# A change to a kernel

A Trainium2 kernel in raw Bass. Each change is traced through the code before it is run; then its result is given, and at the end why.

## The inputs

From the reference program:

~~~python
D_MODEL = 1024
BATCH = 1
SEQ = 256
DEPTH = 1
DEC_BATCH = 1
DEC_SEQ = 1024
PAST_LEN = 128
N_META = 16
RWKV_HEADS = 8
RWKV_HEAD_DIM = 64
RWKV_WIDTH = RWKV_HEADS * RWKV_HEAD_DIM
DIFF_HEADS = 4
DIFF_QK_DIM = 64
DIFF_V_DIM = 2 * DIFF_QK_DIM
DIFF_WIDTH = DIFF_HEADS * DIFF_V_DIM
MIX_WIDTH = RWKV_WIDTH + DIFF_WIDTH
DIFF_QK_WIDTH = DIFF_HEADS * 2 * DIFF_QK_DIM
IN_WIDTH = 3 * RWKV_WIDTH + 2 * DIFF_QK_WIDTH + DIFF_WIDTH
DECAY_LORA = 64
AAA_LORA = 64
GATE_LORA = 160
CONV_WIDTH = 3
ROPE_THETA = 500000.0
ROPE_DIMS = DIFF_QK_DIM // 4
D_FF = -(-8 * D_MODEL // (3 * 256)) * 256
Q_BLOCK = 128
NORM_EPS = 1e-6
GN_EPS = 64e-5
DECAY_SCALE = math.exp(-0.5)
kernel_name = "hymba_rwkv7_diffattn_encoder"
~~~

The reference program's inputs, by name, type and shape:

~~~text
x_prompt: float32 [1, 256, 1024]
x_sample: float32 [1, 1024, 1024]
meta_tokens: float32 [16, 1024]
ln1_g: float32 [1, 1024]
w_in: float32 [1, 1024, 3072]
conv_rkv: float32 [1, 3, 1536]
mix_w: float32 [1, 2, 1024]
mix_a: float32 [1, 2, 1024]
mix_g: float32 [1, 1024]
decay_w0: float32 [1, 2, 512]
decay_w1: float32 [1, 2, 1024, 64]
decay_w2: float32 [1, 2, 64, 512]
aaa_a0: float32 [1, 2, 512]
aaa_a1: float32 [1, 2, 1024, 64]
aaa_a2: float32 [1, 2, 64, 512]
gate_g1: float32 [1, 1024, 160]
gate_g2: float32 [1, 160, 512]
k_k: float32 [1, 512]
k_a: float32 [1, 512]
r_k: float32 [1, 8, 64]
lnx_g: float32 [1, 512]
lnx_b: float32 [1, 512]
q_norm_g: float32 [1, 64]
k_norm_g: float32 [1, 64]
diff_lambdas: float32 [1, 4, 64]
subln_g: float32 [1, 128]
w_out: float32 [1, 1024, 1024]
ln2_g: float32 [1, 1024]
w_gate: float32 [1, 1024, 2816]
w_up: float32 [1, 1024, 2816]
w_down: float32 [1, 2816, 1024]
~~~

## The kernel

This version passes the check below. Parts that the changes do not touch are left out, as marked.

~~~python
import math
from contextlib import ExitStack
import numpy as np
import concourse.bass as bass
from concourse import mybir
from concourse.alu_op_type import AluOpType as ALU
F32 = mybir.dt.float32
F32R = mybir.dt.float32r
ACT = mybir.ActivationFunctionType
AX_X = mybir.AxisListType.X
ds = bass.ds
P = 128
# ... lines 13 to 15 left out
TOK = LEN_A + LEN_B
KT = D // P
CUTS = (0, 512, 1024, TOK)
# ... lines 19 to 21 left out
CH = 64
CH_A, CH_B = -(-LEN_A // CH), -(-LEN_B // CH)
CHUNKS = CH_A + CH_B
PAD_B = CH_A * CH
PTOK = CHUNKS * CH
TT = -(-TOK // P)
RW = 512
FT = RW // P
HEADS = 4
HD = 64
FF = 2816
FFT = FF // P
GL = 160
DECAY = math.exp(-0.5)
LAMBDA_INIT = 0.8 - 0.6 * math.exp(-0.3 * 0)
BLK = 32
GS = 4
# ... lines 39 to 52 left out
def shape_constants():
# ... lines 54 to 62 left out
    for d in range(2):
        before = s[:, None] < t[None, :] if d == 0 else s[:, None] > t[None, :]
        same = s[:, None] == t[None, :]
# ... lines 66 to 88 left out
    wide = {"cos": cos, "sin": sin, "first": first.reshape(P, PTOK), "keep": keep.reshape(P, 2 * CHUNKS)}
    return out, wide
SMALL, WIDE = shape_constants()
SCOLS, _at = {}, 0
for _name, _a in SMALL.items():
    SCOLS[_name] = (_at, _a.shape[1])
    _at += _a.shape[1]
NSMALL = _at
# ... lines 97 to 99 left out
class Ctx(ExitStack):
# ... lines 101 to 103 left out
    def sb(self, name, shape, dtype=F32):
        return self.enter_context(self.nc.sbuf_tensor(f"{self.stage}_{name}", list(shape), dtype))
    def ps(self, name, shape=(P, 512)):
        return self.enter_context(self.nc.psum_tensor(f"{self.stage}_{name}", list(shape), F32))
    def sem(self, name):
        self.sems.append(self.nc.alloc_semaphore(name=f"{self.stage}_{name}"))
        return self.sems[-1]
# ... lines 111 to 115 left out
        for sem in self.sems:
            eng.sem_inc(sem, PRIMED)
class Chain:
    def __init__(self, eng, sem, base=0):
        self.eng, self.sem, self.base, self.n = eng, sem, base, 0
# ... lines 121 to 124 left out
def wide(ap, axis, shape):
    return ap.unsqueeze(axis).to_broadcast(list(shape))
# ... lines 127 to 130 left out
        last = nc.tensor.matmul(out[:, w * head.shape[1]:(w + 1) * head.shape[1]], squares[:, w * P:(w + 1) * P], head,
                                start=True, stop=True)
# ... lines 133 to 136 left out
        last = nc.tensor.matmul(out[:, w * P:w * P + tn], values[:, w * P:(w + 1) * P], ident[:, 0:tn],
                                start=True, stop=True)
# ... lines 139 to 146 left out
def norm_in(nc, g):
    with Ctx(nc, "n1") as c:
# ... lines 149 to 160 left out
        with nc.Block() as block:
            @block.sync
            def _(sp):
                c.prime(sp)
                for lo, hi, sem in GROUPS:
# ... lines 166 to 170 left out
            def _(act):
# ... lines 172 to 177 left out
                nc.scalar.copy(xn[:, 0:1], ss[:, 0:1]).then_inc(squared, 1)
                act.wait_ge(squared, PRIMED + 2)
                nc.scalar.activation(rms[:, :], rstd[:, :], ACT.Sqrt).then_inc(rooted, 1)
                with act.Fori(0, TT) as i:
                    act.wait_ge(taken, PRIMED + i + 1)
                    nc.scalar.copy(g.nh[:, :, ds(i * P, P)], g.nT[:, :, ds(i * P, P)]).then_inc(high, 1)
# ... lines 184 to 224 left out
def project(nc, g):
    MT = 3072 // P
    CONV = 3 * FT
    with Ctx(nc, "pj") as c:
# ... lines 229 to 243 left out
        with nc.Block() as block:
# ... lines 245 to 270 left out
            def _(pe):
                with pe.Fori(0, STEPS) as i:
                    for s in range(2):
                        pe.wait_ge(cut_rest[s], PRIMED + i + 1)
                        for n in range(TN):
                            pe.wait_ge(copied[s], PRIMED + TN * i)
                            for k in range(KT):
                                cols = slice(CUTS[n], CUTS[n + 1])
# ... lines 279 to 283 left out
            def _(act):
                def cut_weights(i, s):
                    act.wait_ge(w_in[s], PRIMED + 16 * i + 16)
                    act.wait_ge(done[s], PRIMED + TN * i)
                    nc.scalar.copy(line(w[s][0]), line(packed[s])).then_inc(cut_high[s], 1)
# ... lines 289 to 333 left out
def lora_in(nc, g):
    CASES = [("mix_w", 0), ("mix_a", 0), ("mix_w", 1), ("mix_a", 1), ("mix_g", 0)]
    ORDER = [4, 0, 1, 2, 3]
    with Ctx(nc, "lo") as c:
# ... lines 338 to 346 left out
        cols = [(0, HD), (HD, HD), (2 * HD, HD), (3 * HD, HD), (4 * HD, GL)]
        c.callback(c.reset)
        with nc.Block() as block:
# ... lines 350 to 364 left out
            def _(dve):
                nT = g.nT
                tile = lambda t, k: t[:, ds(k, 1), 0:TOK].rearrange("p a t -> p (a t)")
                def difference(k):
                    chained = Chain(dve, chain, 2 * k)
                    d, x = tile(delta, k), tile(nT, k)
                    for lo, ln, _p in SEQS:
                        hi = lo + ln
# ... lines 373 to 424 left out
def prep(nc, g):
    with Ctx(nc, "pr") as c:
        slots = lambda name: [c.sb(f"{name}{s}", (P, PTOK)) for s in range(2)]
# ... lines 428 to 432 left out
        q, kk, kds = c.sb("q", (P, PTOK)), c.sb("kk", (P, PTOK)), c.sb("kds", (P, PTOK))
        sg, av, cs, ex, kd = (slots(n) for n in ("sg", "av", "cs", "ex", "kd"))
        e1 = c.sb("e1", (P, PTOK))
        tot = c.sb("tot", (P, 2, CHUNKS))
        st = c.sb("st", (P, 2, 2 * TT))
        sx = [c.sb(f"sx{d}", (P, CHUNKS, 5, CH)) for d in range(2)]
        psa, psb, psq = c.ps("psa", (P, 3 * 512)), c.ps("psb", (P, 3 * 512)), c.ps("psq")
        consts, zeroed = c.sem("consts"), c.sem("zeroed")
# ... lines 441 to 446 left out
        vcopied, ready, chain = c.sem("vcopied"), c.sem("ready"), c.sem("chain")
        par = lambda name, off: cut(g.par_sb, PCOLS[name] + off, 1)
        chunked = lambda t: t[:, :].rearrange("p (c t) -> p c t", t=CH)
        c.callback(c.reset)
        with nc.Block() as block:
            @block.sync
            def _(sp):
                c.prime(sp)
                sp.dma_start(heads[:, :], g.small_of("heads")).then_inc(consts, 16)
                sp.dma_start(head_sum[:, :], g.small_of("head_sum")).then_inc(consts, 16)
                sp.dma_start(ident[:, :], g.small_of("ident")).then_inc(consts, 16)
                sp.dma_start(first[:, :], g.first).then_inc(consts, 16)
                sp.dma_start(keep[:, :, :], g.keep.rearrange("p (d c) -> p d c", d=2)).then_inc(consts, 16)
# ... lines 460 to 470 left out
                for f in range(FT):
                    if f + 1 < FT:
                        load(f + 1)
                    for d in range(2):
                        sp.wait_ge(ready, PRIMED + 2 * f + d + 1)
                        sp.wait_ge(vcopied, PRIMED + 2 * f + d + 1)
                        sp.dma_start(g.sx[d, f], sx[d][:, :, :, :].rearrange("p c x t -> p (c x t)")).then_inc(stored, 16)
# ... lines 478 to 487 left out
            def _(pe):
                def product(ps, lhsT, rhs, sem):
                    for lo in range(0, PTOK, 512):
                        hi = min(lo + 512, PTOK)
# ... lines 492 to 501 left out
                pe.wait_ge(consts, PRIMED + 80)
# ... lines 503 to 523 left out
            def _(act):
# ... lines 525 to 531 left out
                def to_rows(f):
                    act.wait_ge(inverted, PRIMED + f + 1)
                    nc.scalar.copy(q[:, :].rearrange("p (a b) -> p a b", b=HD), by_rows(st[:, 1, :], 2)).then_inc(rows, 1)
# ... lines 535 to 537 left out
                for f in range(FT):
# ... lines 539 to 547 left out
                    for d in range(2):
                        nc.scalar.copy(sx[d][:, :, 4, :], chunked(v[f % 2])).then_inc(vcopied, 1)
                    if ahead:
                        square(f + 1)
                    for d in range(2):
                        act.wait_ge(summed, PRIMED + 2 * f + d + 1)
                        if d:
                            act.wait_ge(ready, PRIMED + 2 * f + 1)
                        nc.scalar.activation(tot[:, d, :], tot[:, d, :], ACT.Exp, scale=-DECAY)
                        nc.scalar.activation(e1[:, :], cs[d][:, :], ACT.Exp, scale=-DECAY).then_inc(exped, 1)
                        nc.scalar.activation(ex[d][:, :], ex[d][:, :], ACT.Exp, scale=-DECAY).then_inc(exped, 1)
                        nc.scalar.activation(cs[d][:, :], cs[d][:, :], ACT.Exp, scale=DECAY).then_inc(exped, 1)
# ... lines 560 to 563 left out
            def _(dve):
# ... lines 565 to 570 left out
                dve.wait_ge(consts, PRIMED + 80)
# ... lines 572 to 574 left out
                for f in range(FT):
                    s = f % 2
                    chained = Chain(dve, chain, f * LINKS)
                    dve.wait_ge(ready, PRIMED + 2 * f)
# ... lines 579 to 583 left out
                    for d in range(2):
                        dve.wait_ge(sig_w, PRIMED + 2 * f + d + 1)
                        dve.wait_ge(sig_a, PRIMED + 2 * f + d + 1)
                        c3 = chunked(cs[d])
                        nc.vector.tensor_scalar(kd[d][:, :], av[d][:, :], -1.0, par("k_a", f), ALU.add, ALU.mult)
                        chained(nc.vector.tensor_tensor_scan(cs[d][:, :], first[:, :], sg[d][:, :], 0.0,
                                                             ALU.mult, ALU.add))
                        nc.vector.tensor_copy(tot[:, d, :].unsqueeze(2), c3[:, :, CH - 1:CH])
                        if d == 0:
                            nc.vector.tensor_tensor(ex[d][:, :], cs[d][:, :], sg[d][:, :], ALU.subtract
                                                    ).then_inc(summed, 1)
                        else:
                            chained(nc.vector.tensor_tensor(chunked(ex[d]), c3[:, :, CH - 1:CH].to_broadcast([P, CHUNKS, CH]),
                                                            c3, ALU.subtract))
                            nc.vector.tensor_tensor(cs[d][:, :], ex[d][:, :], sg[d][:, :], ALU.add
                                                    ).then_inc(summed, 1)
                        last = nc.vector.scalar_tensor_tensor(out=kd[d][:, :], in0=kd[d][:, :], scalar=1.0,
                                                              in1=k[s][:, :], op0=ALU.add, op1=ALU.mult)
                        nc.vector.tensor_tensor(av[d][:, :], kk[:, :], av[d][:, :], ALU.mult)
                    chained(last)
                    dve.wait_ge(stored, PRIMED + 48 * f)
                    chained(nc.vector.tensor_tensor(kds[:, :], kd[0][:, :], kd[1][:, :], ALU.add))
                    nc.vector.scalar_tensor_tensor(out=kds[:, :], in0=r[s][:, :], scalar=par("r_k", f), in1=kds[:, :],
                                                   op0=ALU.mult, op1=ALU.mult).then_inc(scaled_r, 1)
                    for d in range(2):
# ... lines 609 to 619 stand in the diff
                    nc.vector.tensor_tensor(kds[:, :], psb[:, 0:PTOK], v[s][:, :], ALU.mult).then_inc(bonus, 1)
                    assert chained.n == LINKS
def chunk_at(d, n):
    return n if d == 0 else CHUNKS - 1 - n
def turned_about(d, n):
    return d == 1 and n % 2 == 0
HALVES = (slice(0, CH), slice(CH, P))
QUADS = tuple(slice(BLK * q, BLK * (q + 1)) for q in range(P // BLK))
def steps_of(grp):
    return range(grp * GS, min((grp + 1) * GS, CHUNKS))
def solve_in(nc, g):
    VSETS = -(-FT * CHUNKS // UNITS)
    with Ctx(nc, "si") as c:
        ab = [[c.sb(f"ab{d}{s}", (P, GS, FT, 2, CH)) for s in range(2)] for d in range(2)]
        v = c.sb("v", (P, FT, CHUNKS, CH))
        vt = c.sb("vt", (P, FT * CHUNKS, CH))
        same = c.sb("same", (P, CH))
        diag = [c.sb(f"diag{s}", (P, UNITS, BLK)) for s in range(2)]
        below = [c.sb(f"below{s}", (P, UNITS, BLK)) for s in range(2)]
        sets = [c.ps(f"set{s}", (P, 4 * 512)) for s in range(2)]
        ab_loaded = [[c.sem(f"ab_loaded{d}{s}") for s in range(2)] for d in range(2)]
        v_loaded, consts = c.sem("v_loaded"), c.sem("consts")
# ... lines 642 to 649 left out
        with nc.Block() as block:
            @block.sync
            def _(sp):
                sp.dma_start(same[:, :], g.small_of("same")).then_inc(consts, 16)
                for grp in range(NG):
                    if grp >= 2:
                        sp.wait_ge(products, grp - 1)
                    for n in steps_of(grp):
                        for d in range(2):
                            to, sem = ab[d][grp % 2], ab_loaded[d][grp % 2]
                            lo = (chunk_at(d, n) * 5 + 1) * CH
                            rows = [(HALVES[x], HALVES[1 - x]) for x in range(2)] if turned_about(d, n) else [(slice(0, P),) * 2]
                            for here, there in rows:
                                sp.dma_start(to[here, n % GS, :, :, :].rearrange("p f x t -> p f (x t)"),
                                             g.sx[d, :, there, lo:lo + 2 * CH].rearrange("f p x -> p f x")).then_inc(sem, 16)
# ... lines 665 to 678 left out
                sp.dma_start(g.vt_dram, vt[:, :, :].rearrange("p a b -> p (a b)")).then_inc(v_stored, 16)
# ... lines 680 to 683 left out
            def _(pe):
                mm = nc.tensor.matmul
                pe.wait_ge(consts, 16)
                for grp in range(NG):
                    if grp >= 2:
                        pe.wait_ge(below_copied, grp - 1)
                    for d in range(2):
                        pe.wait_ge(ab_loaded[d][grp % 2], loads_until(d, grp))
                    for n in steps_of(grp):
                        for d in range(2):
# ... lines 694 to 700 stand in the diff
                pe.wait_ge(v_loaded, 16 * FT)
                for k in range(VSETS):
                    if k < 2:
                        pe.wait_ge(below_copied, NG - 1 + k)
                    else:
                        pe.wait_ge(v_copied, k - 1)
                    for q in range(k * UNITS, min((k + 1) * UNITS, FT * CHUNKS)):
                        for h in HALVES:
                            last = mm(sets[k % 2][h, q % UNITS * CH:(q % UNITS + 1) * CH], v[h, q // CHUNKS, q % CHUNKS, :],
                                      same[h, :], start=True, stop=True)
                    last.then_inc(v_turned, 1)
            @block.scalar
            def _(act):
                for grp in range(NG):
# ... lines 715 to 720 left out
                    for q, rows in enumerate(QUADS):
                        lo = q % 2 * BLK
                        last = nc.scalar.copy(diag[grp % 2][rows, 0:u, :], got[rows, 0:u, lo:lo + BLK])
                    last.then_inc(diag_copied, 1)
                    for q in (1, 3):
                        last = nc.scalar.copy(below[grp % 2][QUADS[q], 0:u, :], got[QUADS[q], 0:u, 0:BLK])
# ... lines 727 to 737 left out
def substitute(nc, pool, at, inv, tmp, chain):
# ... lines 739 to 744 left out
    for lo in range(0, NG, PAIR):
        grp = slice(lo, lo + PAIR)
        for j in range(BLK - 1):
            rows, cols = BLK - 1 - j, j + 1
# ... lines 749 to 754 left out
def solve_out(nc, g):
    with Ctx(nc, "so") as c:
# ... lines 757 to 767 left out
        with nc.Block() as block:
# ... lines 769 to 799 left out
            def _(pe):
                mm = nc.tensor.matmul
# ... lines 802 to 812 left out
                def second(grp):
# ... lines 814 to 816 left out
                    for u in range(len(steps_of(grp)) * 2 * FT):
                        d = u // FT % 2
                        for h in range(2):
                            q = QUADS[2 * h]
                            one, two = by_row[q, grp, u, :], half[grp % 2][q, u, :]
# ... lines 822 to 831 left out
            def _(act):
                def keep_half(grp):
# ... lines 834 to 837 left out
                    for q in (0, 2):
                        last = nc.scalar.copy(half[grp % 2][QUADS[q], 0:n, :], unit(half_ps[grp % 2][QUADS[q], :], n))
                    last.then_inc(half_copied, 1)
                def keep_whole(grp):
                    k = len(steps_of(grp))
                    act.wait_ge(wholes, grp + 1)
                    for d in range(2):
                        for q in (d, 2 + d):
                            got = unit(whole_ps[grp % 2][QUADS[q], :], k * 2 * FT).rearrange("p (s d f) t -> p s d f t", d=2, f=FT)
                            lo = (1 - d) * BLK
                            last = nc.scalar.copy(est[QUADS[q], grp, 0:k, d, :, lo:lo + BLK], got[:, :, d, :, :])
# ... lines 849 to 852 left out
                        keep_half(grp + 1)
                    keep_whole(grp)
def chunks(nc, g):
    J, W, LAST = FT, FT * CH, CHUNKS - 1
    with Ctx(nc, "ch") as c:
        masks = c.sb("masks", (P, NSMALL))
# ... lines 859 to 880 stand in the diff
        per_load = (16, 48)
        def half_rows(about):
            return [(HALVES[x], HALVES[1 - x]) for x in both] if about else [(slice(0, P),) * 2]
        c.callback(c.reset)
        with nc.Block() as block:
            @block.sync
            def _(sp):
                def load(n):
                    for d in both:
                        if n >= 3:
                            sp.wait_ge(y_ready[d], n - 2)
# ... lines 892 to 903 stand in the diff
                        sp.wait_ge(y_copied[d], n + 1)
                        for here, there in half_rows(turned_about(d, n)):
                            sp.dma_start(g.ydir[d, :, there, lo:lo + CH].rearrange("f p t -> p f t"), ys[d][n % 2][here, :, :]
# ... lines 907 to 914 stand in the diff
                    for f in range(FT):
                        sp.dma_start(v_about[HALVES[x], f, :, :], v_dram[HALVES[1 - x], f, :, 0, :]).then_inc(turned_in, 16)
                load(2)
                for n in range(CHUNKS):
                    if n + 3 < CHUNKS:
                        load(n + 3)
                    store(n)
                for d in both:
                    sp.wait_ge(stored[d][0], (32 if d else 16) * (CHUNKS // 2))
                    sp.wait_ge(stored[d][1], 16 * (CHUNKS // 2))
            @block.gpsimd
            def _(pool):
                for d in both:
                    nc.gpsimd.memset(state[d][0][:, :, :], 0.0).then_inc(zeroed, 1)
            @block.tensor
            def _(pe):
                mm = nc.tensor.matmul
                TILES = ((0, 0), (0, 1), (1, 0), (1, 1))
                def v_of(d, n, x, j):
                    at = chunk_at(d, n)
                    return v_about[HALVES[x], j, at // 2, :] if d and n % 2 else vt[HALVES[x], j, at, :]
# ... lines 936 to 992 stand in the diff
                def u_step(n):
                    for d in both:
                        pe.wait_ge(b_copied[d], n + 1)
                    last = {}
                    for j in range(J):
                        cols = slice(W + j * CH, W + (j + 1) * CH)
                        for x, d in TILES:
                            last[d] = mm(seq_ps[d][HALVES[x ^ d], cols], est_of(d, n, x, j), bst[d][HALVES[x], j, :],
                                         start=True, stop=True)
                    for d in both:
# ... lines 1003 to 1050 stand in the diff
                        with_k(n + 1)
                    u_step(n)
                    if n < LAST:
                        with_b(n + 1)
                        s_step(n)
                    y_step(n)
# ... lines 1057 to 1067 stand in the diff
                def keep_u(d, n):
                    act.wait_ge(u_ready[d], n + 1)
                    copy(flat(ust[d][:, :, :]), seq_ps[d][:, W:2 * W]).then_inc(u_copied[d], 1)
                def keep_y(d, n):
# ... lines 1072 to 1105 stand in the diff
                def keep_u(d, n):
                    dve.wait_ge(u_ready[d], n + 1)
                    nc.vector.tensor_copy(flat(ust[d][:, :, :]), seq_ps[d][:, W:2 * W]).then_inc(u_copied[d], 1)
                def new_state(d, n):
                    about = turned_about(d, n)
                    if n == 0 and about:
                        dve.wait_ge(turned_in, 32 * (FT + 1))
                    decay = e_about[:, :, chunk_at(d, n)] if about else g.etot[:, d, :, chunk_at(d, n)]
# ... lines 1114 to 1133 stand in the diff
    with Ctx(nc, "mo") as c:
        of_tiles = lambda name: [c.sb(f"{name}{f}", (P, PTOK)) for f in range(FT)]
        y0, y1, bon = of_tiles("y0"), of_tiles("y1"), of_tiles("bon")
        sq, rows = c.sb("sq", (P, PTOK)), c.sb("rows", (P, PTOK))
        st = c.sb("st", (P, 2, 2 * TT))
        heads, head_mean, ident = c.sb("heads", (P, P)), c.sb("head_mean", (P, 2)), c.sb("ident", (P, P))
        zero = c.sb("zero", (P, KT, TT * P - TOK))
        hidg, w2 = c.sb("hidg", (P, 2, PTOK)), c.sb("w2", (P, 2, RW))
        psa, psb, psq = c.ps("psa", (P, 3 * 512)), c.ps("psb", (P, 3 * 512)), c.ps("psq")
        consts, gate_in, pads, zeroed, stored = (c.sem(n) for n in ("consts", "gate_in", "pads", "zeroed", "stored"))
# ... lines 1144 to 1150 left out
        with nc.Block() as block:
            @block.sync
            def _(sp):
                c.prime(sp)
                for t, name in ((heads, "heads"), (head_mean, "head_mean"), (ident, "ident")):
                    sp.dma_start(t[:, :], g.small_of(name)).then_inc(consts, 16)
                for f in range(FT):
                    for n, t in enumerate((y0, y1)):
# ... lines 1159 to 1177 left out
            def _(pe):
# ... lines 1179 to 1188 left out
                pe.wait_ge(consts, PRIMED + 48)
# ... lines 1190 to 1249 left out
def attention_in(nc, g):
    with Ctx(nc, "ai") as c:
        two = lambda name: [c.sb(f"{name}{s}", (P, TOK)) for s in range(2)]
# ... lines 1253 to 1262 left out
        consts, zeroed, padded, cosed, sined = (c.sem(n) for n in ("consts", "zeroed", "padded", "cosed", "sined"))
        v_turned, v_copied = c.sem("v_turned"), c.sem("v_copied")
        loaded, v_loaded = [[c.sem(f"{n}{s}") for s in range(2)] for n in ("loaded", "v_loaded")]
        TILES = 2 * HEADS
        with nc.Block() as block:
            @block.sync
            def _(sp):
                c.prime(sp)
                for t, name in ((heads, "head_mean"), (swap, "swap"), (ident, "ident")):
                    sp.dma_start(t[:, :], g.small_of(name)).then_inc(consts, 16)
                sp.dma_start(cos[:, :], g.cos).then_inc(consts, 16)
                sp.dma_start(sin[:, :], g.sin).then_inc(consts, 16)
# ... lines 1275 to 1278 left out
                with sp.Fori(0, HEADS // 2) as i:
                    for s in range(2):
                        if s == 0:
                            sp.wait_ge(normed, PRIMED + TILES)
# ... lines 1283 to 1326 left out
            def _(pe):
                pe.wait_ge(consts, PRIMED + 80)
# ... lines 1329 to 1332 left out
                def tile(i, s, ahead=True):
# ... lines 1334 to 1341 left out
                    for lo in range(0, TOK, 512):
                        hi = min(lo + 512, TOK)
# ... lines 1344 to 1352 left out
                pe.wait_ge(sined, PRIMED + TILES)
                pe.wait_ge(normed, PRIMED + TILES)
# ... lines 1355 to 1363 left out
            def _(dve):
                for s in range(2):
                    nc.vector.memset(sq[s][:, TOK:TT * P], 0.0).then_inc(padded, 1)
                dve.wait_ge(consts, PRIMED + 80)
# ... lines 1368 to 1406 left out
def attention(nc, g):
# ... lines 1408 to 1415 left out
    with Ctx(nc, "at") as c:
# ... lines 1417 to 1427 left out
        consts, chain, lamb = c.sem("consts"), c.sem("chain"), c.sem("lamb")
        two = lambda name: [c.sem(f"{name}0"), c.sem(f"{name}1")]
# ... lines 1430 to 1449 left out
        with nc.Block() as block:
            @block.sync
            def _(sp):
                c.prime(sp)
                sp.dma_start(ident[:, :], g.small_of("ident")).then_inc(consts, 16)
                sp.dma_start(lam[:, :], g.lambdas.partition_broadcast(P)).then_inc(consts, 16)
# ... lines 1456 to 1464 left out
            def _(pe):
                pe.wait_ge(consts, PRIMED + 32)
                mm = nc.tensor.matmul
# ... lines 1468 to 1522 left out
            def _(dve):
                LINKS = 3 * NU
                dve.wait_ge(consts, PRIMED + 32)
# ... lines 1526 to 1580 left out
def attention_out(nc, g):
    with Ctx(nc, "ao") as c:
# ... lines 1583 to 1587 left out
        consts, stored, gained, padded = c.sem("consts"), c.sem("stored"), c.sem("gained"), c.sem("padded")
# ... lines 1589 to 1591 left out
        with nc.Block() as block:
            @block.sync
            def _(sp):
                c.prime(sp)
                sp.dma_start(mean[:, :], g.small_of("mean")).then_inc(consts, 16)
                sp.dma_start(ident[:, :], g.small_of("ident")).then_inc(consts, 16)
# ... lines 1598 to 1617 left out
            def _(pe):
# ... lines 1619 to 1623 left out
                pe.wait_ge(consts, PRIMED + 32)
# ... lines 1625 to 1655 left out
def out_project(nc, g):
    with Ctx(nc, "op") as c:
# ... lines 1658 to 1674 left out
        with nc.Block() as block:
            @block.sync
            def _(sp):
                c.prime(sp)
                def weights_half(b):
                    cols = slice(b * 512, (b + 1) * 512)
# ... lines 1681 to 1779 left out
def ffn_up(nc, g, half):
    wd = HALF_COLS[half]
    cw = wd // 2
    with Ctx(nc, f"fu{half}") as c:
# ... lines 1784 to 1787 left out
        both = lambda name: [c.sem(f"{name}{y}") for y in range(2)]
# ... lines 1789 to 1796 left out
        with nc.Block() as block:
# ... lines 1798 to 1813 left out
            def _(pe):
                pe.wait_ge(n_rest, PRIMED + KT)
                with pe.Fori(0, FFT // 2) as i:
                    for s in range(2):
                        m = 2 * i + s
                        for y in range(2):
                            pe.wait_ge(cut_rest[y], PRIMED + m + 1)
                            pe.wait_ge(multiplied, PRIMED + m - 1)
                            for n in range(2):
                                cols = slice(n * cw, (n + 1) * cw)
# ... lines 1824 to 1828 left out
            def _(act):
                def cut_weights(m, y):
                    act.wait_ge(loaded[y], PRIMED + 16 * m + 16)
                    act.wait_ge(products[y], PRIMED + 2 * m)
                    nc.scalar.copy(line(w[y][0]), line(raw[y])).then_inc(cut_high[y], 1)
                def tile(m, s, ahead=True):
# ... lines 1835 to 1842 left out
                    nc.scalar.copy(row(g.hh, m), gate[:, :]).then_inc(h_high, 1)
# ... lines 1844 to 1847 left out
                for k in range(KT):
                    if half and k % 2 == 0:
                        act.wait_ge(n_loaded[k // 2], PRIMED + 16)
                    nc.scalar.copy(g.nh[:, k, 0:wd], g.n2T[half][:, k, 0:wd]).then_inc(n_high, 1)
# ... lines 1852 to 1887 left out
def ffn_down(nc, g, half):
# ... lines 1889 to 1894 left out
    with Ctx(nc, f"fd{half}") as c:
# ... lines 1896 to 1904 left out
        consts, rows, copied = c.sem("consts"), c.sem("rows"), c.sem("copied")
# ... lines 1906 to 1909 left out
        with nc.Block() as block:
            @block.sync
            def _(sp):
                c.prime(sp)
                sp.dma_start(ident[:, :], g.small_of("ident")).then_inc(consts, 16)
# ... lines 1915 to 1942 left out
            def _(pe):
                pe.wait_ge(consts, PRIMED + 16)
                pe.wait_ge(zeroed, PRIMED + 1)
                def product(i, s):
                    pe.wait_ge(cut_rest[s], PRIMED + i + 1)
                    pe.wait_ge(copied, PRIMED + 4 * i + 2 * s - 2)
                    for n in range(2):
                        cols = slice(n * cw, (n + 1) * cw)
# ... lines 1951 to 1970 left out
            def _(act):
                def cut_weights(i, s):
                    act.wait_ge(loaded[s], PRIMED + 16 * i + 16)
                    act.wait_ge(products[s], PRIMED + 2 * i)
                    nc.scalar.copy(line(w[s][0]), line(raw[s])).then_inc(cut_high[s], 1)
                def copy_out(i, s):
                    act.wait_ge(turned, PRIMED + 2 * i + s)
                    for n in range(2):
                        act.wait_ge(products[s], PRIMED + 2 * i + n + 1)
                        nc.scalar.copy(yT[:, n * cw:(n + 1) * cw], acc[s][n][:, 0:cw]).then_inc(copied, 1)
# ... lines 1981 to 2029 left out
        lo, wd = SCOLS[name]
# ... lines 2031 to 2034 left out
    g.sx = scratch("sx", (2, FT, P, CHUNKS * 5 * CH))
# ... lines 2036 to 2038 left out
    g.vt_dram = scratch("vt", (P, FT * CHUNKS * CH))
# ... lines 2040 to 2063 left out
                    g.vt, g.oT = kept.sb("vt", (P, HEADS, len(VTILES), P)), kept.sb("oT", (P, HEADS, TOK))
# ... lines 2065 to 2125 left out
~~~

## The check

Each version is built for the chip and then run in the instruction-level simulator with its race detector on. The run must end, and the outputs must be finite and agree with the reference within bounds. A version can fail by a data race, a semaphore race, a deadlock, NaN or inf, wrong values, a read of memory that it has not written, or a refusal by the build. The simulator fills memory that was never written with NaN and refuses most reads of bytes that still belong to an earlier tile. The race detector takes semaphore waits and drains, with what follows from them, as order. Queue order serves between TensorE's matmuls and transposes, except in the row-tile case below; on another engine it does not order a compute instruction's write after an earlier compute instruction's read, whatever the distance. It also counts as data races, when nothing orders them, two engines on one PSUM bank and 32-partition quadrant, reads included; two matmuls from different row tiles of one tiling mode into one bank and quadrant; and two Pool instructions in which different Q7 cores both read or both write the same 16 partitions, the cores being counted from each operand's start partition. A wait on an engine's compute instruction covers its earlier compute instructions. Most reads of SBUF or PSUM bytes last written under another tensor's name are refused, padding included.

## Change 1, to the kernel above

~~~diff
--- before.py
+++ after.py
@@ -609,11 +609,11 @@
                         dve.wait_ge(exped, PRIMED + 6 * f + 3 * d + 3)
                         o = lambda x: sx[d][:, :, x, :]
                         nc.vector.tensor_tensor(g.etot[:, d, f, :], tot[:, d, :], keep[:, d, :], ALU.mult)
-                        nc.vector.tensor_tensor(o(0), chunked(r[s]), chunked(e1), ALU.mult)
-                        nc.vector.scalar_tensor_tensor(out=o(1), in0=chunked(kk), scalar=-1.0, in1=chunked(ex[d]),
+                        nc.vector.tensor_tensor(o(3), chunked(r[s]), chunked(e1), ALU.mult)
+                        nc.vector.scalar_tensor_tensor(out=o(2), in0=chunked(kk), scalar=-1.0, in1=chunked(ex[d]),
                                                        op0=ALU.mult, op1=ALU.mult)
-                        nc.vector.tensor_tensor(o(2), chunked(av[d]), chunked(cs[d]), ALU.mult)
-                        nc.vector.tensor_tensor(o(3), chunked(kd[d]), chunked(cs[d]), ALU.mult).then_inc(ready, 1)
+                        nc.vector.tensor_tensor(o(1), chunked(av[d]), chunked(cs[d]), ALU.mult)
+                        nc.vector.tensor_tensor(o(0), chunked(kd[d]), chunked(cs[d]), ALU.mult).then_inc(ready, 1)
                         if f + 1 < FT:
                             (floor, invert)[d](f + 1)
                     dve.wait_ge(products, PRIMED + 5 * f + 5)
@@ -694,7 +694,7 @@
                             for f in range(FT):
                                 at = ((n % GS * 2 + d) * FT + f) * CH
                                 for h in HALVES:
-                                    a, b = (ab[d][grp % 2][h, n % GS, f, x, :] for x in range(2))
+                                    b, a = (ab[d][grp % 2][h, n % GS, f, x, :] for x in range(2))
                                     left, right = (a, b) if d == 0 else (b, a)
                                     last = mm(sets[grp % 2][h, at:at + CH], left, right, start=True, stop=True)
                     last.then_inc(products, 1)
@@ -859,22 +859,26 @@
         mask = {n: masks[:, lo:lo + wd] for n, (lo, wd) in SCOLS.items()}
         per_d = lambda name, shape: [c.sb(f"{name}{d}", shape) for d in range(2)]
         slots = lambda name, shape, n=2: [[c.sb(f"{name}{d}{s}", shape) for s in range(n)] for d in range(2)]
-        ops = slots("ops", (P, J, 4, CH), 3)
+        ops = slots("ops", (P, J, 5, CH), 3)
         again = [c.sb(f"again{s}", (P, J, 2, CH)) for s in range(3)]
-        kra, br, kbt = slots("kra", (P, J, 2, CH)), slots("br", (P, J, CH)), slots("kbt", (P, J, 2, CH))
+        by_k, by_b = slots("by_k", (P, J, 3, CH)), slots("by_b", (P, J, 2, CH))
+        keep_k, keep_b_of = ([c.sb(f"{n}{d}", (P, x, CH)) for d in range(2)] for n, x in (("keep_k", 3), ("keep_b", 2)))
         bst, ust = per_d("bst", (P, J, CH)), per_d("ust", (P, J, CH))
         state, ys = slots("state", (P, J, CH)), slots("ys", (P, J, CH))
         vt, v_about = c.sb("vt", (P, FT, CHUNKS, CH)), c.sb("v_about", (P, FT, CHUNKS // 2, CH))
         e_about = c.sb("e_about", (P, FT, CHUNKS))
-        kra_ps, bry_ps, kbt_ps, seq_ps = ([c.ps(f"{n}{d}") for d in range(2)] for n in ("kra_ps", "bry_ps", "kbt_ps", "seq_ps"))
+        k_ps = [c.ps(f"k_ps{d}", (P, 2, 512)) for d in range(2)]
+        b_ps, seq_ps = ([c.ps(f"{n}{d}") for d in range(2)] for n in ("b_ps", "seq_ps"))
         two = lambda name: [c.sem(f"{name}{d}") for d in range(2)]
         consts, zeroed, turned_in = c.sem("consts"), c.sem("zeroed"), c.sem("turned_in")
         loaded = [[c.sem(f"loaded{d}{s}") for s in range(3)] for d in range(2)]
         stored = [[c.sem(f"stored{d}{s}") for s in range(2)] for d in range(2)]
-        kra_ready, br_ready, kbt_ready, b_ready, u_ready, s_ready, y_ready = (
-            two(n) for n in ("kra_ready", "br_ready", "kbt_ready", "b_ready", "u_ready", "s_ready", "y_ready"))
-        kra_masked, br_masked, kbt_copied, b_copied, u_copied, s_new, y_copied = (
-            two(n) for n in ("kra_masked", "br_masked", "kbt_copied", "b_copied", "u_copied", "s_new", "y_copied"))
+        with_k_ready, with_b_ready, b_ready, u_ready, s_ready, y_ready = (
+            two(n) for n in ("with_k_ready", "with_b_ready", "b_ready", "u_ready", "s_ready", "y_ready"))
+        k_masked, b_masked, b_copied, u_copied, s_new, y_copied = (
+            two(n) for n in ("k_masked", "b_masked", "b_copied", "u_copied", "s_new", "y_copied"))
+        v_first, filled = c.sem("v_first"), c.sem("filled")
+        Y = 6 * CH
         flat = lambda ap: ap.rearrange("p a b -> p (a b)")
         pair = lambda ap: ap.rearrange("p (j t) -> p j t", j=J)
         both = (0, 1)
@@ -892,12 +896,13 @@
                         sem, lo = loaded[d][n % 3], chunk_at(d, n) * 5 * CH
                         about = turned_about(d, n)
                         for here, there in half_rows(about):
-                            sp.dma_start(ops[d][n % 3][here, :, :, :].rearrange("p j x t -> p j (x t)"),
+                            sp.dma_start(ops[d][n % 3][here, :, 0:4, :].rearrange("p j x t -> p j (x t)"),
                                          g.sx[d, :, there, lo:lo + 4 * CH].rearrange("f p x -> p f x")).then_inc(sem, 16)
                         if d == 1:
                             for here, there in half_rows(not about):
                                 sp.dma_start(again[n % 3][here, :, :, :].rearrange("p j x t -> p j (x t)"),
-                                             g.sx[d, :, there, lo:lo + 2 * CH].rearrange("f p x -> p f x")).then_inc(sem, 16)
+                                             g.sx[d, :, there, lo + 2 * CH:lo + 4 * CH].rearrange("f p x -> p f x")
+                                             ).then_inc(sem, 16)
                 def store(n):
                     for d in both:
                         lo = chunk_at(d, n) * CH
@@ -907,8 +912,14 @@
                                          ).then_inc(stored[d][n % 2], 16)
                 sp.dma_start(masks[:, :], g.small).then_inc(consts, 16)
                 load(0)
-                sp.dma_start(vt[:, :, :, :].rearrange("p f c t -> p (f c t)"), g.vt_dram).then_inc(consts, 16)
+                v_in = g.vt_dram.rearrange("p (f c t) -> p f c t", f=FT, t=CH)
+                def load_v(lo, hi, sem):
+                    sp.dma_start(vt[:, :, lo:hi, :].rearrange("p f c t -> p f (c t)"),
+                                 v_in[:, :, lo:hi, :].rearrange("p f c t -> p f (c t)")).then_inc(sem, 16)
+                load_v(0, 2, v_first)
+                load_v(CHUNKS - 2, CHUNKS, v_first)
                 load(1)
+                load_v(2, CHUNKS - 2, consts)
                 v_dram = g.vt_dram.rearrange("p (f m z t) -> p f m z t", f=FT, z=2, t=CH)
                 for x in both:
                     sp.dma_start(e_about[HALVES[x], :, :], g.etot[HALVES[1 - x], 1, :, :]).then_inc(turned_in, 16)
@@ -936,57 +947,47 @@
                 def est_of(d, n, x, j):
                     return g.est[HALVES[x], n // GS, (n % GS * 2 + d) * FT + j, :]
                 def ra_of(d, n, x, j, which):
-                    return (again if d else ops[0])[n % 3][HALVES[x], j, which, :]
+                    return again[n % 3][HALVES[x], j, which, :] if d else ops[0][n % 3][HALVES[x], j, 2 + which, :]
                 def with_k(n):
                     for d in both:
                         pe.wait_ge(loaded[d][n % 3], per_load[d] * (n // 3 + 1))
                         if n:
-                            pe.wait_ge(kra_masked[d], n)
+                            pe.wait_ge(k_masked[d], n)
+                        if n >= 2:
+                            pe.wait_ge(y_copied[d], n - 1)
                     last = {}
                     for j in range(J):
                         for x, d in TILES:
                             o = ops[d][n % 3]
-                            last[d] = mm(kra_ps[d][HALVES[x ^ d], 2 * j * CH:(2 * j + 2) * CH], o[HALVES[x], j, 3, :],
-                                         flat(o[HALVES[x], j, 0:2, :]), start=True, stop=True)
+                            last[d] = mm(k_ps[d][HALVES[x ^ d], j // 2, j % 2 * 3 * CH:(j % 2 + 1) * 3 * CH], o[HALVES[x], j, 0, :],
+                                         flat(o[HALVES[x], j, 2:5, :]), start=True, stop=True)
                     for d in both:
-                        last[d].then_inc(kra_ready[d], 1)
+                        last[d].then_inc(with_k_ready[d], 1)
                 def with_b(n):
-                    for d in both:
-                        if n >= 2:
-                            pe.wait_ge(y_copied[d], n - 1)
-                        elif n:
-                            pe.wait_ge(br_masked[d], n)
+                    if n:
+                        for d in both:
+                            pe.wait_ge(b_masked[d], n)
                     last = {}
                     for j in range(J):
                         for x, d in TILES:
                             o = ops[d][n % 3]
-                            last[d] = mm(bry_ps[d][HALVES[x ^ d], j * CH:(j + 1) * CH], o[HALVES[x], j, 2, :],
-                                         o[HALVES[x], j, 0, :], start=True, stop=True)
+                            last[d] = mm(b_ps[d][HALVES[x ^ d], 2 * j * CH:(2 * j + 2) * CH], o[HALVES[x], j, 1, :],
+                                         flat(o[HALVES[x], j, 3:5, :]), start=True, stop=True)
                     for d in both:
-                        last[d].then_inc(br_ready[d], 1)
-                    if n:
-                        for d in both:
-                            pe.wait_ge(kbt_copied[d], n)
-                    for j in range(J):
-                        for y in both:
-                            for x, d in TILES:
-                                last[d] = mm(kbt_ps[d][HALVES[x ^ d], (2 * j + y) * CH:(2 * j + y + 1) * CH],
-                                             ops[d][n % 3][HALVES[x], j, 3 - y, :], mask["same"][HALVES[x]], start=True, stop=True)
-                    for d in both:
-                        last[d].then_inc(kbt_ready[d], 1)
+                        last[d].then_inc(with_b_ready[d], 1)
                 def b_step(n):
                     for d in both:
-                        pe.wait_ge(kra_masked[d], n + 1)
+                        pe.wait_ge(k_masked[d], n + 1)
                         if n:
                             pe.wait_ge(s_new[d], n)
                     last = {}
                     for j in range(J):
                         cols = slice(j * CH, (j + 1) * CH)
                         for x, d in TILES:
-                            mm(seq_ps[d][HALVES[x ^ d], cols], kra[d][n % 2][HALVES[x], j, 1, :], v_of(d, n, x, j),
+                            mm(seq_ps[d][HALVES[x ^ d], cols], by_k[d][n % 2][HALVES[x], j, 0, :], v_of(d, n, x, j),
                                start=True, stop=False)
                         for x, d in TILES:
-                            last[d] = mm(seq_ps[d][HALVES[x ^ d], cols], ra_of(d, n, x, j, 1), state[d][n % 2][HALVES[x], j, :],
+                            last[d] = mm(seq_ps[d][HALVES[x ^ d], cols], ra_of(d, n, x, j, 0), state[d][n % 2][HALVES[x], j, :],
                                          start=False, stop=True)
                     for d in both:
                         last[d].then_inc(b_ready[d], 1)
@@ -1003,48 +1004,51 @@
                         last[d].then_inc(u_ready[d], 1)
                 def s_step(n):
                     for d in both:
-                        pe.wait_ge(kbt_copied[d], n + 1)
+                        pe.wait_ge(b_masked[d], n + 1)
                         pe.wait_ge(u_copied[d], n + 1)
                     last = {}
                     for j in range(J):
                         cols = slice(j * CH, (j + 1) * CH)
                         for x, d in TILES:
-                            mm(seq_ps[d][HALVES[x ^ d], cols], kbt[d][n % 2][HALVES[x], j, 0, :], v_of(d, n, x, j),
+                            mm(seq_ps[d][HALVES[x ^ d], cols], by_k[d][n % 2][HALVES[x], j, 2, :], v_of(d, n, x, j),
                                start=True, stop=False)
                         for x, d in TILES:
                             mm(seq_ps[d][HALVES[x ^ d], cols], mask["same"][HALVES[x]], state[d][n % 2][HALVES[x], j, :],
                                start=False, stop=False)
                         for x, d in TILES:
-                            last[d] = mm(seq_ps[d][HALVES[x ^ d], cols], kbt[d][n % 2][HALVES[x], j, 1, :], ust[d][HALVES[x], j, :],
+                            last[d] = mm(seq_ps[d][HALVES[x ^ d], cols], by_b[d][n % 2][HALVES[x], j, 1, :], ust[d][HALVES[x], j, :],
                                          start=False, stop=True)
                     for d in both:
                         last[d].then_inc(s_ready[d], 1)
                 def y_step(n):
                     for d in both:
                         pe.wait_ge(u_copied[d], n + 1)
-                        pe.wait_ge(br_masked[d], min(n + 2, CHUNKS))
+                        pe.wait_ge(b_masked[d], n + 1)
+                        pe.wait_ge(k_masked[d], min(n + 2, CHUNKS))
                         if n:
                             pe.wait_ge(y_copied[d], n)
                     last = {}
                     for j in range(J):
-                        cols = slice(W + j * CH, W + (j + 1) * CH)
+                        to = lambda x, d: k_ps[d][HALVES[x ^ d], j // 2, Y + j % 2 * CH:Y + (j % 2 + 1) * CH]
                         for x, d in TILES:
-                            mm(bry_ps[d][HALVES[x ^ d], cols], v_of(d, n, x, j), kra[d][n % 2][HALVES[x], j, 0, :],
+                            mm(to(x, d), v_of(d, n, x, j), by_k[d][n % 2][HALVES[x], j, 1, :],
                                start=True, stop=False)
                         for x, d in TILES:
-                            mm(bry_ps[d][HALVES[x ^ d], cols], state[d][n % 2][HALVES[x], j, :], ra_of(d, n, x, j, 0),
+                            mm(to(x, d), state[d][n % 2][HALVES[x], j, :], ra_of(d, n, x, j, 1),
                                start=False, stop=False)
                         for x, d in TILES:
-                            last[d] = mm(bry_ps[d][HALVES[x ^ d], cols], ust[d][HALVES[x], j, :], br[d][n % 2][HALVES[x], j, :],
+                            last[d] = mm(to(x, d), ust[d][HALVES[x], j, :], by_b[d][n % 2][HALVES[x], j, 0, :],
                                          start=False, stop=True)
                     for d in both:
                         last[d].then_inc(y_ready[d], 1)
-                pe.wait_ge(consts, 32)
+                pe.wait_ge(filled, 6)
                 pe.wait_ge(zeroed, 2)
                 with_k(0)
                 with_b(0)
+                pe.wait_ge(v_first, 32)
                 for n in range(CHUNKS):
                     if n == 1:
+                        pe.wait_ge(consts, 32)
                         pe.wait_ge(turned_in, 32 * (FT + 1))
                     b_step(n)
                     if n < LAST:
@@ -1057,11 +1061,6 @@
             @block.scalar
             def _(act):
                 copy = nc.scalar.copy
-                def keep_kbt(d, n):
-                    act.wait_ge(kbt_ready[d], n + 1)
-                    if n >= 2:
-                        act.wait_ge(s_ready[d], n - 1)
-                    copy(kbt[d][n % 2][:, :, :, :].rearrange("p j x t -> p (j x t)"), kbt_ps[d][:, :]).then_inc(kbt_copied[d], 1)
                 def keep_b(d, n):
                     act.wait_ge(b_ready[d], n + 1)
                     copy(flat(bst[d][:, :, :]), seq_ps[d][:, 0:W]).then_inc(b_copied[d], 1)
@@ -1072,34 +1071,31 @@
                     act.wait_ge(y_ready[d], n + 1)
                     if n >= 2:
                         act.wait_ge(stored[d][n % 2], (32 if turned_about(d, n) else 16) * (n // 2))
-                    copy(flat(ys[d][n % 2][:, :, :]), bry_ps[d][:, W:2 * W]).then_inc(y_copied[d], 1)
-                for d in both:
-                    keep_kbt(d, 0)
+                    copy(ys[d][n % 2][:, :, :].rearrange("p (a j) t -> p a (j t)", a=2), k_ps[d][:, :, Y:Y + 2 * CH]
+                         ).then_inc(y_copied[d], 1)
                 for n in range(CHUNKS):
                     keep_b(0, n)
                     keep_u(0, n)
-                    if n < LAST:
-                        for d in both:
-                            keep_kbt(d, n + 1)
                     for d in both:
                         keep_y(d, n)
             @block.vector
             def _(dve):
                 tt = nc.vector.tensor_tensor
-                incl_strict = [masks[:, SCOLS[f"incl{d}"][0]:SCOLS[f"incl{d}"][0] + 2 * CH].rearrange("p (x t) -> p x t", x=2)
-                               for d in both]
-                def mask_kra(d, n):
-                    dve.wait_ge(kra_ready[d], n + 1)
+                def mask_k(d, n):
+                    dve.wait_ge(with_k_ready[d], n + 1)
                     if n >= 2:
                         dve.wait_ge(y_ready[d], n - 1)
-                    tt(kra[d][n % 2][:, :, :, :], kra_ps[d][:, :].rearrange("p (j x t) -> p j x t", j=J, x=2),
-                       wide(incl_strict[d], 1, (P, J, 2, CH)), ALU.mult).then_inc(kra_masked[d], 1)
-                def mask_br(d, n):
-                    dve.wait_ge(br_ready[d], n + 1)
+                    for a in both:
+                        last = tt(by_k[d][n % 2][:, 2 * a:2 * a + 2, :, :],
+                                  k_ps[d][:, a, 0:Y].rearrange("p (j x t) -> p j x t", j=2, x=3),
+                                  wide(keep_k[d][:, :, :], 1, (P, 2, 3, CH)), ALU.mult)
+                    last.then_inc(k_masked[d], 1)
+                def mask_b(d, n):
+                    dve.wait_ge(with_b_ready[d], n + 1)
                     if n >= 2:
                         dve.wait_ge(y_ready[d], n - 1)
-                    tt(br[d][n % 2][:, :, :], pair(bry_ps[d][:, 0:W]), wide(mask[f"incl{d}"], 1, (P, J, CH)), ALU.mult
-                       ).then_inc(br_masked[d], 1)
+                    tt(by_b[d][n % 2][:, :, :, :], b_ps[d][:, :].rearrange("p (j x t) -> p j x t", j=J, x=2),
+                       wide(keep_b_of[d][:, :, :], 1, (P, J, 2, CH)), ALU.mult).then_inc(b_masked[d], 1)
                 def keep_b(d, n):
                     dve.wait_ge(b_ready[d], n + 1)
                     nc.vector.tensor_copy(flat(bst[d][:, :, :]), seq_ps[d][:, 0:W]).then_inc(b_copied[d], 1)
@@ -1114,20 +1110,30 @@
                     dve.wait_ge(s_ready[d], n + 1)
                     tt(state[d][(n + 1) % 2][:, :, :], pair(seq_ps[d][:, 0:W]), decay.unsqueeze(2).to_broadcast([P, J, CH]), ALU.mult
                        ).then_inc(s_new[d], 1)
-                dve.wait_ge(consts, 32)
+                dve.wait_ge(consts, 16)
+                for slot in range(3):
+                    for d in both:
+                        nc.vector.tensor_copy(ops[d][slot][:, :, 4, :], wide(mask["same"], 1, (P, J, CH))).then_inc(filled, 1)
                 for d in both:
-                    mask_kra(d, 0)
+                    for x, name in enumerate((f"strict{d}", f"incl{d}")):
+                        nc.vector.tensor_copy(keep_k[d][:, x, :], mask[name])
+                    nc.vector.memset(keep_k[d][:, 2, :], 1.0)
+                    nc.vector.tensor_copy(keep_b_of[d][:, 0, :], mask[f"incl{d}"])
+                    nc.vector.memset(keep_b_of[d][:, 1, :], 1.0).then_inc(filled, 1)
+                dve.wait_ge(filled, 8)
                 for d in both:
-                    mask_br(d, 0)
+                    mask_k(d, 0)
+                for d in both:
+                    mask_b(d, 0)
                 for n in range(CHUNKS):
                     keep_b(1, n)
                     if n < LAST:
                         for d in both:
-                            mask_kra(d, n + 1)
+                            mask_k(d, n + 1)
                     keep_u(1, n)
                     if n < LAST:
                         for d in both:
-                            mask_br(d, n + 1)
+                            mask_b(d, n + 1)
                         for d in both:
                             new_state(d, n)
 def mix_out(nc, g):
~~~

### Trace

1. The hunks in order.
 - prep, dve: the slot order in `sx` is reversed: o(0)=kd·cs (k), o(1)=av·cs (b), o(2)=−kk·ex (a), o(3)=r·e1 (r). Slot 4 stays v.
 - solve_in, pe: `b, a = (ab[...x...])`.
 - chunks, allocations: `ops` has 5 columns; `by_k`, `by_b`, `keep_k`, `keep_b_of`, `k_ps` (2 banks per d), `b_ps`, `seq_ps`; new semaphores; `Y = 6*CH`.
 - chunks, sync: ops columns 0:4 loaded, `again` from lo+2CH, v in three pieces.
 - pe: with_k, with_b, b_step, s_step, y_step and start waits.
 - act: keep_kbt removed, keep_y reads `k_ps`.
 - dve: mask_k, mask_b, and filling of `ops[...,4,:]`, keep_k, keep_b_of.

2. Slot order against readers. solve_in loads `lo = (chunk*5+1)*CH`, 2·CH wide, so slots 1,2. Before, these were a (1) and b (2); now b (1) and a (2). `b, a = (... for x in range(2))` gives b=x0=slot 1, a=x1=slot 2. left/right are unchanged. Slot 4 of `sx` (v) is untouched. In prep, `ready` sits on the last of the four writes, as before, and the inputs are the same, so its order holds. Closed.

3. The ops in chunks: columns 0..3 = k, b, a, r. `ra_of` for d=0 reads 2+which, so which 0 is a and 1 is r. For d=1, `again` holds slots 2,3: a, r. Before, which 0 was r and 1 was a; b_step now uses 0 (a), y_step uses 1 (r). Both match.

4. with_k: stationary k, moving `o[..., 2:5, :]` = a, r, identity, N=192. Output columns 0..64 = k·a (strict), 64..128 = k·r (incl), 128..192 = k transposed. Old: moving 0:2 = r, a, masked incl, strict. keep_k: x=0 strict, x=1 incl, x=2 ones. b_step uses by_k[...,0] (old kra 1, strict); y_step by_k 1 (old kra 0); s_step by_k 2 (old kbt y=0 = ops 3 = k, transposed). All match. with_b: b with r, I; by_b 0 masked incl, by_b 1 = b transposed. s_step uses by_b 1, y_step by_b 0. Match.

5. Does the identity column carry the right matrix? `mask["same"]` is (P, CH) and was used on each half as the right operand of the transposing product, so each half holds the identity. Its copy by `wide(..., 1, (P,J,CH))` into `ops[d][slot][:, :, 4, :]` broadcasts over J. Moving `flat(o[HALVES[x], j, 2:5, :])` is contiguous. The DMA writes only 0:4, so column 4 is never overwritten. Row halves turned about do not touch column 4 either.

6. PSUM layout. `k_ps` is 2·512 fp32 per d = 2 banks; d=2 gives 4; b_ps 2, seq_ps 2: 8 banks total, exactly the limit. Per bank a: j%2·192 → 0..384, then Y=384: two columns of 64, 384..512. Fits. b_ps: 4·128=512. Fits.

7. Row tiles: tile (x, d) has rows x and columns x^d. For d=0, x=0 and x=1 write different halves; for d=1 the bank is another tensor. Thus each (bank, half) always receives from one row tile x: k_ps[d] half h gets x=h^d. Same for all steps. No two row tiles meet in one bank and quadrant.

8. Accumulation bits. y_step opens `start=True` in bank j//2 of k_ps, then two accumulates, per j in sequence, so each group ends before the next start in that bank and half. Within j, each (x,d) target differs in bank or quadrant. with_k products are single. Closed.

9. Engine conflicts on k_ps. The bank pair is now shared by with_k (pe writes), mask_k (dve reads 0:Y), y_step (pe writes), keep_y (act reads Y:). PE order: b_step(n), with_k(n+1), u_step(n), with_b(n+1), s_step(n), y_step(n).
 - with_k(n) waits `k_masked[d] >= n` (mask of n−1 done) and for n>=2 `y_copied >= n-1` (y of n−2 copied). with_k(n+1) comes before y_step(n), after y_step(n−1): the last y is n−1, needing y_copied >= n. For argument m=n+1, the wait is y_copied >= m−1 = n. Good; m=1 has no earlier y. For m=2, y_copied >= 1 covers y_step(0).
 - y_step(n) waits k_masked >= min(n+2, CHUNKS): mask of n+1 done, and y_copied >= n. At n=LAST, CHUNKS masks have been done. Good.
 - DVE mask_k(n+1) against act keep_y(n−1): mask_k waits with_k_ready >= n+2, which follows with_k(n+1), after y_copied n. Ordered. keep_y(n) against mask_k(n+1): y_step waited for that mask. Ordered.
 - with_k_ready is raised on last[d]; a wait covers earlier ones of PE.

10. b_ps: with_b(n) waits b_masked >= n; only DVE reads it. Fine. with_b has no `loaded` wait; with_k precedes it on the queue with that wait. s_step waits b_masked n+1 and u_copied; by_k's k_masked n+1 was waited in b_step. y_step waits b_masked n+1.

11. SBUF reuse. by_k[n%2] written by mask_k(n) after y_ready n−1 (y_step(n−2), which follows s_step(n−2) on PE). Fine; same for by_b. At n=1 the other slot is used. ops[n%3] reload by load(n), n>=3, waits y_ready >= n−2, i.e. y_step(n−3) done; all readers of ops n−3 precede. Does `with_b`'s ops read precede? Yes.

12. Deadlock trial, n=0: with_k(0) needs filled 6 and loaded; with_b(0) nothing. DVE: masks for 0 and mask_b 0. b_step(0) needs k_masked 1. DVE keep_b(1,0) waits b_ready; then mask_k(·,1) needs with_k(1), which needs k_masked 1: fine. keep_u waits u_step(0), which needs both b_copied, from act keep_b(0,0) and dve. mask_b(1) needs with_b(1), which needs b_masked 1. new_state needs s_step(0): b_masked 1, u_copied. y_step(0) needs k_masked 2. b_step(1) needs s_new 1. with_k(2) needs y_copied 1: act keep_y(0) after y_step(0). Act keep_b(0,1) follows keep_y(0). DVE keep_b(1,1) needs only b_step(1). No cycle. Last: with_k skipped; min clamps. CHUNKS even use of `stored` is unchanged.

13. `filled`: the six copies raise 1..6, then each d raises one more: 8. PE waits `filled >= 6`: could the keep masks' increments meet it? DVE completes in order, so values climb in issue order; the detector takes a wait on an engine's instruction to cover earlier ones, and the seventh increment follows the first six. All increments are one engine's. The DVE wait at 8 covers keep_k (the memsets and copies without increments precede the raised one). The consts semaphore: masks load +16, load_v(2, CHUNKS−2) +16, both DMAs on one semaphore. `dve.wait_ge(consts, 16)` could be met by a mixture: 8 from masks and 8 from the v piece, as both may be in flight. Is the v piece issued only after masks completed? Sync issues masks, load(0), v_first ×2, load(1), then consts again, with loads below 3 taking no wait. Nothing orders them. The Trainium skill's DMA page says that two in-flight DMAs sharing one semaphore can pass a partial wait before the first has fully landed. Previously every waiter took 32, the whole count. Here wait 16 may be met by different increments.

14. The same for v_first: waited at 32, total 32: closed. Its columns 0:2 and CHUNKS−2: cover b_step(0) with chunk 0 and CHUNKS−1. s_step(0), y_step(0) likewise; n=1 waits consts 32 first. Another sharer of DMA semaphores with partial waits: `loaded[d][slot]` repeats, but its next load waits on y_ready, after the earlier wait. Closed. Does some omitted line, 15 to 20 of that class, order it? The sync hunk and context print all issues from masks to v_dram; only `load` bodies intervene, and n<3 skips the wait there. Nothing closes it.

15. Other legality: `keep_k[d][:, 0, :]` fp32 copies in SBUF, `tt` with one PSUM input and an SBUF mask, memset on vector: legal. keep_y's act copy reads a 3-D PSUM pattern across two banks, with out `p a (j t)`; matching shapes (P,2,128). SBUF growth: ops 6·4·64·4 = 6144 bytes more, by_k/by_b 4·(4·5·64·4)=20480 against old kra+br+kbt of the same 20480; keep tiles 2·5·256=2560. About 8.5 KiB in all; the total cannot be formed.

16. Ranking: arithmetic, banks and waits among engines hold. The one fault is `dve.wait_ge(consts, 16)` with two unordered DMAs of 16 on `consts`. It stands on the semaphore itself, and the detector should flag it whichever lands first. The data read of `masks` would be unordered too, but the wait is the first object. Forecast: semaphore race.

Verdict before the run: it fails with a semaphore race (chance of passing: 7 in 100).

### Result

The version failed with a semaphore race.

~~~text
SemaphoreRace: SP (I-7071) increments semaphore 139:ch_consts from 16 to 32 and is not ordered after DVE (I-11915)'s wait for it >= 16, which can be met by SP (I-7060) (incremented it to 16) and also by this update: on hardware the wait may pass after either.
~~~

## Trying a fix

Step 13 found it: SP I-7060 is the masks DMA (0 to 16), I-7071 the `load_v(2, CHUNKS - 2, consts)` DMA (16 to 32), and DVE I-11915 the wait for 16. The last v piece needs its own semaphore; `v_first` and `turned_in` are waited at full totals.

~~~diff
--- before.py
+++ after.py
@@ -878,5 +878,5 @@
         k_masked, b_masked, b_copied, u_copied, s_new, y_copied = (
             two(n) for n in ("k_masked", "b_masked", "b_copied", "u_copied", "s_new", "y_copied"))
-        v_first, filled = c.sem("v_first"), c.sem("filled")
+        v_first, v_rest, filled = c.sem("v_first"), c.sem("v_rest"), c.sem("filled")
         Y = 6 * CH
         flat = lambda ap: ap.rearrange("p a b -> p (a b)")
@@ -920,5 +920,5 @@
                 load_v(CHUNKS - 2, CHUNKS, v_first)
                 load(1)
-                load_v(2, CHUNKS - 2, consts)
+                load_v(2, CHUNKS - 2, v_rest)
                 v_dram = g.vt_dram.rearrange("p (f m z t) -> p f m z t", f=FT, z=2, t=CH)
                 for x in both:
@@ -1049,5 +1049,5 @@
                 for n in range(CHUNKS):
                     if n == 1:
-                        pe.wait_ge(consts, 32)
+                        pe.wait_ge(v_rest, 16)
                         pe.wait_ge(turned_in, 32 * (FT + 1))
                     b_step(n)
~~~

`consts` now receives only the masks DMA, so 16 is its full count. PE still gets `masks` through DVE's wait and `filled`, and the remaining v columns through `v_rest` before n == 1. One semaphore is added, against four fewer paired ones in the change. No new wait cycle arises. The remaining risk is a fault hidden by the first, in banks, slot order or unprinted readers of `sx`; the recount found none. Chance of passing: 88 in 100.

The patched version passed the check.

By the printed code 16 on `consts` now means masks alone, and the run shows no second fault in the check; the patched version was not run on a chip. The patch cures the fault and gives up no overlap: the DVE still starts on the masks, and the PE still waits for the last v piece only at `n == 1`. The printed code shows no other DMA semaphore in `chunks` to mend. The full totals named for `v_first` and `turned_in` recount right.

## Why change 1 failed

The rule behind the message is this: an increment that a wait did not count, and by which the wait can also be met, must be ordered after the wait or after the increments it counted. Before the change `dve.wait_ge(consts, 32)` took the full total, so no increment was left over. The Trainium skill's DMA page counts each engine's +1 separately and says that two DMAs in flight on one semaphore can fill a wait before the first has landed. So on a chip the DVE could copy stale `masks` into `ops`, `keep_k` and `keep_b_of`; not run.

The trace in hindsight. Step 13 decided it. Step 14 has a false aside, "some omitted line, 15 to 20 of that class": `chunks` is printed in full between the base and the diff, so no line of it is left out; its conclusion stands. Recounted and right: the slot order in steps 2 to 4, the eight PSUM banks of step 6, the waits of steps 9 to 12, and the 6144 + 2560 bytes of step 15. The patched version keeps all of these, and the `filled >= 6` wait, so those doubts are settled for the check. Step 16's unordered read of `masks` is not in the message.

To carry over. When a wait is lowered from the full total of a DMA semaphore to part of it, list every DMA that adds to that semaphore and check that the increments the wait does not count are ordered after the wait or after the increments that it counts.
